# A change to a kernel

A Trainium2 kernel in Tile for eight cores. Each change is traced through the code before it is run; then its result is given, and at the end why.

## The inputs

From the reference program:

~~~python
D_MODEL = 1024
BATCH = 1
SEQ = 256
DEPTH = 2
HEAD_DIM = 64
ROPE_THETA = 10000.0
Q_BLOCK = 128
NORM_EPS = 1e-6
NEG_INF = -1e30
NSA_HEADS = 8
NSA_GROUPS = 2
NSA_HPG = NSA_HEADS // NSA_GROUPS
CMP_LEN = 32
CMP_STRIDE = 16
CMP_HIDDEN = 256
SEL_LEN = 64
SEL_TOPN = 16
WINDOW = 512
FORCE_SCORE = 1e4
RET_HEADS = 4
RET_QK_DIM = 64
RET_V_DIM = 128
RET_CHUNK = 128
FOX_HEADS = 8
D_FF = 2816
N_EXPERTS = 8
TOP_K = 2
D_FF_EXPERT = 3584
N_DENSE = (DEPTH + 1) // 2
N_MOE = DEPTH // 2
NSA_Q = NSA_HEADS * HEAD_DIM
NSA_KV = NSA_GROUPS * HEAD_DIM
RET_QK = RET_HEADS * RET_QK_DIM
RET_V = RET_HEADS * RET_V_DIM
FOX_W = FOX_HEADS * HEAD_DIM
IN_SPLITS = (NSA_Q, NSA_KV, NSA_KV, NSA_KV, NSA_KV, NSA_KV, NSA_KV, 3 * NSA_HEADS,
             RET_QK, RET_QK, RET_V, RET_V,
             FOX_W, FOX_W, FOX_W, FOX_HEADS,
             3 * D_MODEL)
D_IN = sum(IN_SPLITS)
kernel_name = 'hybrid_nsa_retention_fox_moe_block'
_drawn_inputs = setup_float32
def setup_float32(seed: int = 0) -> dict:
    key = jax.random.key(0)
    keys = iter(jax.random.split(key, 32))
    def nrm(shape, scale):
        return jax.random.normal(next(keys), shape, jnp.float32) * scale
    D = D_MODEL
    L_dh = CMP_LEN * HEAD_DIM
    return {
        'x': nrm((BATCH, SEQ, D), 1.0),
        'c': nrm((BATCH, D), 1.0),
        'ada_w': nrm((DEPTH, D, 6 * D), 0.5 * D ** -0.5),
        'ada_b': nrm((DEPTH, 6 * D), 0.02),
        'norm_mix': 1.0 + nrm((DEPTH, D), 0.02),
        'norm_ffn': 1.0 + nrm((DEPTH, D), 0.02),
        'w_in': nrm((DEPTH, D, D_IN), D ** -0.5),
        'cmp_k_pe': nrm((DEPTH, CMP_LEN, HEAD_DIM), 0.1),
        'cmp_k_w1': nrm((DEPTH, L_dh, CMP_HIDDEN), L_dh ** -0.5),
        'cmp_k_w2': nrm((DEPTH, CMP_HIDDEN, HEAD_DIM), CMP_HIDDEN ** -0.5),
        'cmp_v_pe': nrm((DEPTH, CMP_LEN, HEAD_DIM), 0.1),
        'cmp_v_w1': nrm((DEPTH, L_dh, CMP_HIDDEN), L_dh ** -0.5),
        'cmp_v_w2': nrm((DEPTH, CMP_HIDDEN, HEAD_DIM), CMP_HIDDEN ** -0.5),
        'fox_f_bias': 3.0 + nrm((DEPTH, FOX_HEADS), 0.5),
        'w_read_nsa': nrm((DEPTH, NSA_Q, D), NSA_Q ** -0.5),
        'w_read_ret': nrm((DEPTH, RET_V, D), RET_V ** -0.5),
        'w_read_fox': nrm((DEPTH, FOX_W, D), FOX_W ** -0.5),
        'w_out': nrm((DEPTH, D, D), D ** -0.5),
        'ffn_w1': nrm((N_DENSE, D, D_FF), D ** -0.5),
        'ffn_w3': nrm((N_DENSE, D, D_FF), D ** -0.5),
        'ffn_w2': nrm((N_DENSE, D_FF, D), D_FF ** -0.5),
        'router_w': nrm((N_MOE, D, N_EXPERTS), D ** -0.5),
        'moe_w1': nrm((N_MOE, N_EXPERTS, D, D_FF_EXPERT), D ** -0.5),
        'moe_w3': nrm((N_MOE, N_EXPERTS, D, D_FF_EXPERT), D ** -0.5),
        'moe_w2': nrm((N_MOE, N_EXPERTS, D_FF_EXPERT, D), D_FF_EXPERT ** -0.5),
        'final_norm': 1.0 + nrm((D,), 0.02),
    }
def setup_float32(seed=0):
    import zlib
    import numpy as np
    out = dict(_drawn_inputs(seed))
    spreads = {}
    factors = {'norm_mix': 4.91,
     'norm_ffn': 3.58,
     'cmp_k_pe': 8.0,
     'cmp_k_w2': 2.843,
     'cmp_v_pe': 6.912,
     'final_norm': 2.804}
    for name, (base, spread) in spreads.items():
        noise = np.random.default_rng([zlib.crc32(name.encode()), seed]).standard_normal(out[name].shape)
        drawn = base * np.exp(spread * noise) if base else spread * noise
        out[name] = __import__('jax').numpy.asarray(drawn.astype(out[name].dtype))
    for name, factor in factors.items():
        out[name] = (out[name] * factor).astype(out[name].dtype)
    return out
def setup_inputs():
    return {k: jnp.asarray(v).astype(jnp.bfloat16) for k, v in setup_float32(0).items()}
~~~

## The kernel

This version passes the check below. Parts that the changes do not touch are left out, as marked.

~~~python
import math
import numpy as np
import ml_dtypes
import concourse.bass as bass
from concourse import mybir
BF = mybir.dt.bfloat16
F32 = mybir.dt.float32
H = mybir.dt.float16
U16 = mybir.dt.uint16
ALU = mybir.AluOpType
ACTF = mybir.ActivationFunctionType
AX = mybir.AxisListType
AXES = ("core_a", "core_b", "hbm")
GROUPS = [list(range(8))]
EPS = 1e-6
NEG = -1e30
TMW = 352
CAP = 64
NCH = 14
PW = 262
def input_shard_spec():
    return {
# ... lines 23 to 40 left out
def _tables():
# ... lines 42 to 62 left out
    ang = np.arange(256, dtype=np.float64)[None, :] * np.tile(inv, 4)[:, None]
# ... lines 64 to 84 left out
def kernel(tc, ins, outs):
    nc = tc.nc
    pe, dve, act, pool, sp = nc.tensor, nc.vector, nc.scalar, nc.gpsimd, nc.sync
    T = {k: nc.inline_tensor(v, name="tab_" + k) for k, v in _tables().items()}
    pid = nc.partition_id()
    ORDERED = {pe.engine, dve.engine, act.engine}
    SYNC = mybir.DependencyInfo(mybir.DependencyClass.Sync, mybir.DependencyReason.DATA)
# ... lines 92 to 97 left out
    ):
# ... lines 99 to 101 left out
        def load(out, in_, split=1):
            n = out.shape[1]
            for q in range(split):
                z = slice(q * n // split, (q + 1) * n // split)
                i = sp.dma_start(out=out if split == 1 else out[:, z], in_=in_ if split == 1 else in_[:, z])
                if len(_chain) >= _depth[0]:
                    tc.add_manual_dep(i.ins, _chain[-_depth[0]].ins.name, SYNC, reason="pace")
                _chain.append(i)
        CB = 12288
        OFF = {"ada": 0, "f13": CB, "f2": 23552}
        o_ = 29696
        for nm, n in (("TM", TMW), ("KV", 128), ("A", 128), ("B", 128), ("C", 128), ("E", 64)):
            OFF[nm], o_ = o_, o_ + 16 * n
        for nm, n in (("k1", 8192), ("v1", 8192), ("k2", 256), ("v2", 256), ("RG", 2048), ("MG", 6144), ("rd", 2048), ("rr", 1024), ("wo", 2048)):
            OFF[nm], o_ = o_, o_ + n
        RING = (o_ + 31) // 32 * 32
        assert RING >= 6 * CB
        def wt(nm, shape, l):
            return rp.tile(shape, BF, name=f"{nm}_{l}", offset=OFF[nm])
        def PS(dt=F32):
            _cnt[0] += 1
            w = 512 if dt == F32 else 1024
            return pp.tile([128, w], dt, name=f"ps{_cnt[0]}", tag="ps")
        def mm(out, lhsT, rhs, start, stop):
            return pe.matmul(out, lhsT=lhsT, rhs=rhs, start=start, stop=stop)
        def warm(n):
            p = PS()
            for _ in range(n):
                mm(p[:, 0:256], identb, identb_t[:, 2:4, :], True, True)
        def tt_(name="t"):
            return tp.tile([128, 257], F32, name=name, tag="t", bufs=4)
        def rab(name="rab"):
            return tp.tile([128, 256], F32, name=name, tag="rab", bufs=4)
        rows = cp.tile([128, 128], BF, name="rows")
        nc.gpsimd.memset(rows[:], 0.0)
        ada = [None, None]
        def load_ada(l):
            w = wt("ada", [128, 8, 768], l)
            for h in range(2):
                load(
                    w[:, :, h * 384 : (h + 1) * 384],
                    ins["ada_w"][l, :, h * 384 : (h + 1) * 384].rearrange("(k p) f -> p k f", p=128),
                    2,
                )
            ada[l] = w
        sp.dma_start(out=rows[0:8, :], in_=ins["c"][0, :].rearrange("(k p) -> k p", p=128))
        identb_t = cp.tile([128, 4, 128], BF, name="cbt")
        sp.dma_start(out=identb_t[:], in_=T["cb"][:, :, :])
        load_ada(0)
        identb, cmask, _, onesb = (identb_t[:, k, :] for k in range(4))
# ... lines 152 to 160 left out
        xs = cp.tile([128, 2, 128], BF, name="xs")
        act.dma_start(out=xs[:], in_=ins["x"][0].rearrange("(j p) d -> p j d", p=128))
        identf = cp.tile([128, 128], F32, name="identf")
        act.dma_start(out=identf[:], in_=T["identf"][:, :])
        identh_t = cp.tile([128, 128], H, name="identh")
        act.dma_start(out=identh_t[:], in_=T["ch"][:, :])
        identh = identh_t[:]
        Rmf = cp.tile([128, 128], F32, name="Rmf")
        cs = cp.tile([128, 4, 256], F32, name="cs")
        U = cp.tile([128, 256], H, name="U")
        iota1 = cp.tile([128, 256], H, name="iota1")
        cmt = cp.tile([128, 2, 16], F32, name="cm")
        dec = cp.tile([128, 256], F32, name="dec")
        fb = cp.tile([128, 2], BF, name="fb")
        rw = cp.tile([128, 8, 8], BF, name="rw")
        def load_tables():
            load(cs[:], T["cs"][:, :, :])
            load(Rmf[:], T["Rm"][:, :])
            load(U[:], T["U"][:, :])
            load(fb[:], ins["fox_f_bias"][:, :].rearrange("l o -> o l").to_broadcast([128, 2]))
        def load_tables2():
            load(cmt[:], T["cm"][:, :, :])
            load(dec[:], T["dec"][bass.ds(pid * 128, 128), :])
        nhalf = cp.tile([128, 2], F32, name="nhalf")
# ... lines 185 to 187 left out
        colsb = cp.tile([128, 128], BF, name="colsb")
        dve.tensor_copy(colsb[:], rt[:, 0:128])
        cols = cp.tile([128, 32], F32, name="cols")
# ... lines 191 to 194 left out
        xT = ap.tile([128, 256], F32, name="xT", tag="xT", bufs=2)
        dve.tensor_copy(xT[:], xp[:, 0:256])
        th = tp.tile([128, 8], F32, name="thc")
        act.activation(th[:], cols[:, 0:8], ACTF.Tanh, scale=0.5)
        sc2 = tp.tile([128, 8], F32, name="sc2")
        dve.scalar_tensor_tensor(sc2[:], in0=th[:], scalar=1.0, in1=cols[:, 0:8], op0=ALU.add, op1=ALU.mult)
        scb = cp.tile([128, 8], H, name="scb")
        dve.tensor_scalar(scb[:], in0=sc2[:], scalar1=0.5, scalar2=None, op0=ALU.mult)
        _ag = [0]
        def allgather(mine, w, pool_=None, tag=None, bufs=1):
            _ag[0] += 1
            ev = (pool_ or ap).tile([128, 8, w], H, name=f"ev{_ag[0]}", tag=tag or f"ev{_ag[0]}", bufs=bufs)
            with tc.collective(replica_groups=GROUPS, shared_outs=[ev[:]], sems=1) as cc:
                (recv,) = cc.sems
                inc = cc.remote_dma_broadcast_einops(
                    ev[:].bitcast(U16), mine.bitcast(U16), remote_sem=recv, repeat="R p f -> S p R f"
                )
                cc.wait_inc(recv, inc, acquire=[ev[:]])
            return ev
        mods, shs = [None, None], [None, None]
        def mod_mm(l, mine):
            w = ada[l]
            p = PS()
            for j in range(6):
                for k in range(8):
                    mm(p[:, j : j + 1], w[:, k, j * 128 : (j + 1) * 128], scb[:, k : k + 1], k == 0, k == 7)
            dve.tensor_tensor(mine.bitcast(F32), in0=p[:, 0:6], in1=cols[:, 8 + 6 * l : 14 + 6 * l], op=ALU.add)
        def mod_fin(l, ev):
            g = cp.tile([128, 48], F32, name="modg")
            dve.tensor_copy(g[:].rearrange("p (r c) -> p r c", c=6), ev.bitcast(F32))
            m = cp.tile([128, 8], F32, name=f"mod{l}")
# ... lines 226 to 230 left out
            sh = cp.tile([128, 2, 8], H, name=f"sh{l}")
            dve.tensor_copy(sh[:, 0, :], g[:, 0:8])
            dve.tensor_tensor(sh[:, 1, :], in0=g[:, 0:8], in1=sh[:, 0, :], op=ALU.subtract)
            sh2 = cp.tile([128, 8], F32, name=f"shf{l}")
            dve.tensor_copy(sh2[:], g[:, 24:32])
            mods[l], shs[l] = m, (sh, sh2)
        modp = cp.tile([128, 12], H, name="modp")
        mod_mm(0, modp[:])
        mod_fin(0, allgather(modp[:], 12, cp)[:])
        def send_x(x, gsc, sh, low=False):
            w = PW + 258 if low else PW
            pay = ap.tile([128, w], H, name=f"pay{_ag[0]}", tag="pay")
            sq = tp.tile([128, 256], BF, name="sq")
# ... lines 244 to 260 left out
        def get_rstd(ev):
            ss = tp.tile([128, 2], F32, name="ss")
            dve.tensor_reduce(
                ss[:], in_=ev[:, :, 258:262].bitcast(F32).rearrange("p r j -> p j r"), axis=AX.X, op=ALU.add
            )
            v = tp.tile([128, 2], F32, name="var")
            dve.tensor_scalar(v[:], in0=ss[:], scalar1=1.0 / 1024, scalar2=EPS, op0=ALU.mult, op1=ALU.add)
            r = tp.tile([128, 2], F32, name="rstd", bufs=2)
            pool.tensor_tensor(r[:], in0=v[:], in1=nhalf[:], op=ALU.pow)
            return r
        def rstd_row(r):
            p = PS()
            for j in range(2):
                mm(p[:, j * 128 : (j + 1) * 128], r[:, j : j + 1].to_broadcast([128, 128]), identf[:], True, True)
            rx = tp.tile([128, 257], F32, name="rx")
            pool.memset(rx[:, 256:257], 1.0)
            act.copy(rx[:, 0:256], p[:, 0:256])
            return rx
        W = {}
        def load_in(l):
# ... lines 281 to 283 left out
            def new(nm, n):
                W[nm] = wt(nm, [128, 8, n], l)
                return W[nm]
            def ld(w, c, s, n):
                load(w[:, :, c : c + n], src[l, :, s].rearrange("(k p) f -> p k f", p=128), 1 if n < 128 else 2)
            w = new("KV", 128)
# ... lines 290 to 339 left out
        def mixing(l, ev, x, m):
            w = dict(W)
            sh = shs[l][0]
            TM = w["TM"]
            def wcol(nm, c=0):
                return lambda k: w[nm][:, k, c : c + 128]
            def proj(lhs, low=False, lo=0):
                p = PS()
                for k in range(8):
                    mm(p[lo:128, 0:257], lhs(k), ev[:, k, 0:257], k == 0, k == 7 and not low)
                if low:
                    for k in range(8):
                        mm(p[lo:128, 0:257], lhs(k), ev[:, k, PW : PW + 257], False, k == 7)
                return p
            def evac(p, rx, lo=0):
                t = tt_()
                dve.tensor_tensor(t[lo:128], in0=p[lo:128, 0:257], in1=rx[lo:128], op=ALU.mult)
                return t
            half = bass.ds((pid % 2) * 128, 128)
            def tmbias():
                bp = PS()
                for k in range(8):
                    mm(bp[:, 0:TMW], sh[:, 0, k : k + 1].to_broadcast([128, 128]), TM[:, k, :], k == 0, False)
                    mm(bp[:, 320:TMW], sh[:, 1, k : k + 1].to_broadcast([128, 128]), TM[:, k, 320:TMW], False, k == 7)
                b = tp.tile([128, TMW], F32, name="btm")
                act.copy(b[:], bp[:, 0:TMW])
                return b
            r = get_rstd(ev)
            vt = ap.tile([128, 2, 320], H, name=f"vt{l}", tag="vt")
            zg = tp.tile([128, 2, 32], F32, name="zg")
            def tmproj(j):
                p = PS()
                for k in range(8):
                    mm(p[:, 0:TMW], ev[:, k, j * 128 : (j + 1) * 128], TM[:, k, :], k == 0, False)
                    mm(p[:, 320:TMW], ev[:, k, PW + j * 128 : PW + (j + 1) * 128], TM[:, k, 320:TMW], False, k == 7)
                return p
            def zgate(j, p):
                dve.scalar_tensor_tensor(
                    zg[:, j, :], in0=p[:, 320:352], scalar=r[:, j : j + 1], in1=bias_tm[:, 320:352], op0=ALU.mult, op1=ALU.add
                )
            def vtok(j, p):
                dve.scalar_tensor_tensor(
                    vt[:, j, :], in0=p[:, 0:320], scalar=r[:, j : j + 1], in1=bias_tm[:, 0:320], op0=ALU.mult, op1=ALU.add
                )
            def rot(t, z):
                p = PS()
                mm(p[z, 0:257], Rmf[z, z], t[z, :], True, True)
                return p
            def rope_a(t, c, z):
                a = rab("ra")
                act.activation(a[z], t[z, 0:256], ACTF.Identity, bias=t[z, 256:257])
                pool.tensor_tensor(a[z], in0=a[z], in1=cs[z, c, :], op=ALU.mult)
                return a
            def rope_s(p, z):
                rbs = tp.tile([128, 1], F32, name="rbs", bufs=2)
                act.copy(rbs[z], p[z, 256:257])
                return rbs
            def rope_b(p, rbs, c, z):
                b = rab("rb")
                dve.scalar_tensor_tensor(b[z], in0=p[z, 0:256], scalar=rbs[z], in1=cs[z, c + 1, :], op0=ALU.add, op1=ALU.mult)
                return b
            def rope_o(a, b, nm, eng, z):
                o = tp.tile([128, 256], F32, name="q" + nm)
                eng.tensor_tensor(o[z], in0=a[z], in1=b[z], op=ALU.add)
                return o
            al, hi_ = slice(0, 128), slice(64, 128)
            def split(dst, src, n):
                dve.tensor_copy(dst[:, :, 0:n], src)
                dve.tensor_tensor(dst[:, :, n : 2 * n], in0=src, in1=dst[:, :, 0:n], op=ALU.subtract)
            def pairs(src, h0, nm, eng):
                x2 = tp.tile([128, 2, 256], H, name="x2" + nm)
# ... lines 411 to 419 left out
                else:
                    eng.tensor_tensor(x2[oth, 1, 1:256], in0=src[z, 1:256], in1=x2[own, 0, 0:255], op=ALU.subtract)
                    first = tp.tile([128, 1], H, name="first")
# ... lines 423 to 425 left out
            def hid_bias(nm, peoff):
                p = PS()
                for ht in range(2):
                    for j in range(16):
                        mm(p[:, ht : ht + 1], w[nm + "1"][:, j, ht * 128 : ht * 128 + 128], colsb[:, peoff + j : peoff + j + 1], j == 0, j == 15)
                b = tp.tile([128, 2], F32, name="hbias" + nm)
                act.copy(b[:], p[:, 0:2])
                return b
            def hid_mm(x2, nm):
                h = PS()
                for ht in range(2):
                    for j in range(16):
                        mm(h[:, ht * 32 : ht * 32 + 30], w[nm + "1"][:, j, ht * 128 : ht * 128 + 128], x2[:, :, 2 * j : 2 * j + 225 : 16], j == 0, j == 15)
                return h
            def hid_a(h, nm, hb_):
                hp = h[:, 0:64].rearrange("p (t n) -> p t n", n=32)
                lo = tp.tile([128, 2, 15], F32, name="cl" + nm)
                act.copy(lo[:], hp[:, :, 15:30])
                hv = tp.tile([128, 2, 15], F32, name="ch" + nm)
                for ht in range(2):
                    dve.scalar_tensor_tensor(
                        hv[:, ht], in0=hp[:, ht, 0:15], scalar=hb_[:, ht : ht + 1], in1=lo[:, ht], op0=ALU.add, op1=ALU.add
                    )
                t = tp.tile([128, 2, 15], F32, name="ct" + nm)
                act.activation(t[:], hv[:], ACTF.Tanh, scale=0.5)
                return hv, t
            def hid_b(hvt, nm):
                hv, t = hvt
                u = tp.tile([128, 2, 15], F32, name="cu" + nm)
                dve.scalar_tensor_tensor(u[:], in0=t[:], scalar=1.0, in1=hv[:], op0=ALU.add, op1=ALU.mult)
                f = tp.tile([128, 2, 15], F32, name="cf" + nm)
                dve.tensor_scalar(f[:], in0=u[:], scalar1=0.5, scalar2=None, op0=ALU.mult)
                s = tp.tile([128, 2, 30], H, name="cs" + nm)
                split(s, f[:], 15)
                return s
            def scores(q, k, fox=False):
                S = PS()
                mm(S[:, 0:128], q[:, 0:128], k[:, 0:128], True, False)
                mm(S[:, 128:384], q[:, 128:256], k[:, 0:256], False, False)
                if fox:
                    for h in range(2):
                        mm(S[:, 0:128], lneg[:, h, 0:1].to_broadcast([128, 128]), U[:, 0:128], False, False)
                        mm(S[:, 128:384], lneg[:, h, 0:1].to_broadcast([128, 128]), U[:, 0:256], False, False)
                        mm(S[:, 256:384], lneg[:, h, 1:2].to_broadcast([128, 128]), U[:, 0:128], False, False)
                mm(S[:, 0:128], identb, cmask, False, False)
                mm(S[:, 256:384], identb, cmask, False, True)
                return S
            def smax(S):
                mx = tp.tile([128, 2], F32, name="mx", bufs=2)
                dve.reduce_max(mx[:, 0:1], in_=S[:, 0:128], axis=AX.X)
                dve.reduce_max(mx[:, 1:2], in_=S[:, 128:384], axis=AX.X)
                nm = tp.tile([128, 2], F32, name="nm", bufs=2)
                dve.tensor_scalar(nm[:], in0=mx[:], scalar1=-0.125, scalar2=None, op0=ALU.mult)
                return nm
            def sexp(S, nm):
                P = tp.tile([128, 384], H, name="P", bufs=3)
                sm = tp.tile([128, 2], F32, name="sm", bufs=3)
                act.activation(P[:, 0:128], S[:, 0:128], ACTF.Exp, bias=nm[:, 0:1], scale=0.125, accum_out=sm[:, 0:1])
                act.activation(P[:, 128:384], S[:, 128:384], ACTF.Exp, bias=nm[:, 1:2], scale=0.125, accum_out=sm[:, 1:2])
                return P, sm
            def diag(sm, g, eng=dve):
                rc = tp.tile([128, 2], F32, name="rc", bufs=2)
                dve.reciprocal(rc[:], sm[:])
                if g is not None:
                    rg_ = tp.tile([128, 2], F32, name="rgt", bufs=2)
                    eng.tensor_tensor(rg_[:], in0=rc[:], in1=gate[:, :, g], op=ALU.mult)
                    rc = rg_
                D = tp.tile([128, 2, 128], H, name="D", bufs=2)
                for j in range(2):
                    eng.tensor_scalar(D[:, j, :], in0=identh, scalar1=rc[:, j : j + 1], scalar2=None, op0=ALU.mult)
                return D
            def ptrans(P, D):
                PT = PS()
                mm(PT[:, 0:128], P[:, 0:128], D[:, 0, :], True, True)
                mm(PT[:, 128:256], P[:, 128:256], D[:, 1, :], True, True)
                mm(PT[:, 256:384], P[:, 256:384], D[:, 1, :], True, True)
                return PT
            def ptcopy(PT):
                pt = tp.tile([128, 384], H, name="pt", bufs=2)
                act.copy(pt[:], PT[:, 0:384])
                return pt
            def values(pt, v, O, first, last):
                mm(O[:, 0:256], v[:, 0, :], pt[:, 0:256], first, False)
                mm(O[:, 128:256], v[:, 1, :], pt[:, 256:384], False, last)
# ... lines 510 to 530 left out
            bk = pairs(kv, 0, "k", dve)
            bv = pairs(kv, 64, "v", pool)
            sA = rope_s(rA, al)
            zgate(0, pT0)
# ... lines 535 to 537 left out
            vtok(0, pT0)
            if not early:
                hbk = hid_bias("k", 32 + l * 32)
            hk_ = hid_mm(bk, "k")
# ... lines 542 to 546 left out
            bB = rope_b(rB, sB, 2, al)
            if not early:
                hbv = hid_bias("v", 48 + l * 32)
            hv_ = hid_mm(bv, "v")
# ... lines 551 to 557 left out
            fz = tp.tile([128, 2], F32, name="fz")
            dve.tensor_scalar(
                fz[:], in0=zg[:, :, 24:32][:, :, bass.ds(pid, 1)].rearrange("p j o -> p (j o)"), scalar1=fb[:, l : l + 1], scalar2=None, op0=ALU.add
            )
            fabs = tp.tile([128, 2], F32, name="fabs")
            dve.scalar_tensor_tensor(fabs[:], in0=fz[:], scalar=-1.0, in1=fz[:], op0=ALU.mult, op1=ALU.max)
            gz = tp.tile([128, 2, 3], F32, name="gz")
            dve.tensor_copy(
                gz[:], zg[:, :, 0:24].rearrange("p j (g h) -> p j g h", h=8)[:, :, :, bass.ds(pid, 1)].rearrange("p j g o -> p j (g o)")
            )
            gth = tp.tile([128, 2, 3], F32, name="gth")
            fe = tp.tile([128, 2], F32, name="fe")
            act.activation(fe[:], fabs[:], ACTF.Exp, scale=-1.0)
            act.activation(gth[:], gz[:], ACTF.Tanh, scale=0.5)
            fl = tp.tile([128, 2], F32, name="fl")
            act.activation(fl[:], fe[:], ACTF.Ln, bias=1.0)
            fmin = tp.tile([128, 2], F32, name="fmin")
            dve.tensor_scalar(fmin[:], in0=fz[:], scalar1=0.0, scalar2=None, op0=ALU.min)
            kcp = PS()
            for ht in range(2):
                for q in range(2):
                    mm(kcp[0:64, 0:15], w["k2"][:, ht, :], hk[:, ht, q * 15 : q * 15 + 15], ht + q == 0, ht + q == 2)
            kc = tp.tile([64, 15], F32, name="kc")
# ... lines 581 to 585 left out
            vc = tp.tile([15, 64], H, name="vc")
            dve.tensor_copy(vc[:], vcp[0:15, 0:64])
            pE = proj(lambda k: w["E"][:, k, :], False, 64)
            Sc = PS()
            for j in range(2):
# ... lines 591 to 596 left out
            aE = tp.tile([128, 128], F32, name="aE")
# ... lines 598 to 600 left out
            fd = tp.tile([128, 2], F32, name="fd")
            dve.tensor_tensor(fd[:], in0=fl[:], in1=fmin[:], op=ALU.subtract)
            ln8 = tp.tile([128, 2], F32, name="ln8")
            dve.tensor_scalar(ln8[:], in0=fd[:], scalar1=8.0, scalar2=None, op0=ALU.mult)
            lneg = tp.tile([128, 2, 2], H, name="lneg")
            dve.tensor_copy(lneg[:, 0, :], ln8[:])
            dve.tensor_tensor(lneg[:, 1, :], in0=ln8[:], in1=lneg[:, 0, :], op=ALU.subtract)
            gate = tp.tile([128, 2, 3], F32, name="gate")
            dve.tensor_scalar(gate[:], in0=gth[:], scalar1=0.5, scalar2=0.5, op0=ALU.mult, op1=ALU.add)
            sc = tp.tile([128, 2, 15], F32, name="sc")
            dve.tensor_tensor(sc[:], in0=Sc[:, 0:32].rearrange("p (j n) -> p j n", n=16)[:, :, 0:15], in1=cmt[:, :, 0:15], op=ALU.add)
            cmx = tp.tile([128, 2], F32, name="cmx")
            dve.reduce_max(cmx[:], in_=sc[:], axis=AX.X)
            sd = tp.tile([128, 2, 15], F32, name="sd")
            dve.tensor_tensor(sd[:], in0=sc[:], in1=cmx[:].unsqueeze(2).to_broadcast([128, 2, 15]), op=ALU.subtract)
            Pc = tp.tile([128, 2, 15], F32, name="Pc")
            act.activation(Pc[:], sd[:], ACTF.Exp, scale=0.125)
            Sfox = scores(qA[64:128], kB[64:128], fox=True)
            Dsel = diag(Psel[1], 1, pool)
            tC = evac(pC, rx)
            rC = rot(tC, al)
# ... lines 622 to 629 left out
            bE = tp.tile([128, 128], F32, name="bE")
            dve.scalar_tensor_tensor(bE[hi_], in0=rE[hi_, half], scalar=sE[hi_], in1=cs[hi_, 1, half], op0=ALU.add, op1=ALU.mult)
            qE = tp.tile([128, 128], F32, name="qE")
# ... lines 633 to 635 left out
            I = PS()
            for kh in range(2):
                mm(I[:, kh * 128 : kh * 128 + 128], kC[hi_, kh * 128 : kh * 128 + 128], qE[hi_], True, True)
            csm = tp.tile([128, 2], F32, name="csm")
            dve.reduce_sum(csm[:], in_=Pc[:], axis=AX.X)
            crc = tp.tile([128, 2], F32, name="crc")
            dve.reciprocal(crc[:], csm[:])
            crg = tp.tile([128, 2], F32, name="crg")
            dve.tensor_tensor(crg[:], in0=crc[:], in1=gate[:, :, 0], op=ALU.mult)
            crv = tp.tile([128, 2], F32, name="crv")
            dve.tensor_tensor(crv[:], in0=crg[:], in1=cmt[:, :, 15], op=ALU.mult)
            Pn = tp.tile([128, 2, 15], H, name="Pn")
# ... lines 648 to 651 left out
            for j in range(2):
                mm(PTc[0:15, j * 128 : (j + 1) * 128], Pn[:, j, :], identh, True, True)
            mwin = smax(Swin)
            Pwin = sexp(Swin, mwin)
            im = tp.tile([128, 256], H, name="im")
            dve.tensor_tensor(im[:], in0=I[:, 0:256], in1=dec[:], op=ALU.mult)
            Dfox = diag(Pfox[1], None, pool)
            ptc = tp.tile([15, 256], H, name="ptc")
            act.copy(ptc[:], PTc[0:15, 0:256])
# ... lines 661 to 667 left out
            st = tp.tile([128, 6], F32, name="bst")
            dve.bn_stats(st[:], o[:, 0:128])
            mv = tp.tile([128, 2], F32, name="mv")
            dve.bn_aggr(mv[:], st[:])
            ve = tp.tile([128, 1], F32, name="ve")
            dve.tensor_scalar(ve[:], in0=mv[:, 1:2], scalar1=EPS, scalar2=None, op0=ALU.add)
            rs = tp.tile([128, 1], F32, name="rrs")
            pool.tensor_tensor(rs[:], in0=ve[:], in1=nhalf[:, 0:1], op=ALU.pow)
            PTwin = ptrans(Pwin[0], Dwin)
            ptwin = ptcopy(PTwin)
# ... lines 678 to 680 left out
            pay = ap.tile([128, 384], H, name=f"payo{l}", tag="payo")
            tF = evac(pF, rx)
            hb = tp.tile([128, 1], F32, name="hb", bufs=2)
            dve.tensor_scalar(hb[:], in0=tF[:, 256:257], scalar1=0.5, scalar2=None, op0=ALU.mult)
            zF = tp.tile([128, 128], F32, name="zF")
            dve.tensor_scalar(zF[:], in0=tF[:, half], scalar1=0.5, scalar2=hb[:], op0=ALU.mult, op1=ALU.add)
            hF = tp.tile([128, 128], F32, name="hF")
            act.activation(hF[:], zF[:], ACTF.Tanh)
            oc = tp.tile([128, 128], H, name="oc")
            dve.tensor_scalar(oc[:], in0=o[:, 0:128], scalar1=mv[:, 0:1], scalar2=rs[:], op0=ALU.subtract, op1=ALU.mult)
            values(ptwin, vt[:, :, 64:128], On[0:64], False, True)
            OrT = PS()
            mm(OrT[:, 0:128], oc[:], identh, True, True)
            sF = tp.tile([128, 128], F32, name="sF")
            dve.scalar_tensor_tensor(sF[:], in0=hF[:], scalar=1.0, in1=zF[:], op0=ALU.add, op1=ALU.mult)
            act.copy(pay[64:128, 0:256], Of[64:128, 0:256])
            act.copy(pay[0:64, 0:256], On[0:64, 0:256])
            dve.tensor_tensor(pay[:, 256:384], in0=OrT[:, 0:128], in1=sF[:], op=ALU.mult)
            evo = allgather(pay[:], 384, tag="evo")
            pM += [proj(wcol("MG", 128 * j)) for j in (1, 2)]
            mg = ap.tile([128, 268], H, name=f"mgd{l}", tag="mgd")
# ... lines 702 to 704 left out
            G = tp.tile([128, 3, 256], F32, name="G")
            for j in range(3):
                t = evac(pM[j], rx)
                hb = tp.tile([128, 1], F32, name="hb", bufs=2)
                dve.tensor_scalar(hb[:], in0=t[:, 256:257], scalar1=0.5, scalar2=None, op0=ALU.mult)
                act.activation(G[:, j, :], t[:, 0:256], ACTF.Tanh, bias=hb[:], scale=0.5)
                if j:
                    dve.tensor_scalar(G[:, j - 1, :], in0=G[:, j - 1, :], scalar1=0.5, scalar2=0.5, op0=ALU.mult, op1=ALU.add)
# ... lines 713 to 736 left out
            xn = ap.tile([128, 256], F32, name=f"xm{l}", tag="xT", bufs=2)
# ... lines 738 to 746 left out
        for q in range(2):
            load(f13[:, :, q, :], ins["ffn_w1" if q == 0 else "ffn_w3"][0].rearrange("(k p) f -> p k f", p=128), 4)
        load_ada(1)
        f2 = wt("f2", [128, 8, 3, 128], 0)
        w2v = ins["ffn_w2"][0].rearrange("(r u) f -> u r f", u=352)
        for t in range(3):
            n = 128 if t < 2 else 96
            load(f2[0:n, :, t, :], w2v[t * 128 : t * 128 + n])
        with tc.manual_schedule(engines=ORDERED):
            x1, evm = mixing(0, ev, xT, m)
        ev = send_x(x1, m[:, 7:8], m[:, 3:4])
        load_in(1)
        load_read(1)
        load(iota1[:], T["io"][:, :])
        load(rw[:], ins["router_w"][0].rearrange("(k p) e -> p k e", p=128))
        w13v = [ins[n][0, 0].rearrange("(k p) f -> p k f", p=128) for n in ("moe_w1", "moe_w3")]
        w2m = ins["moe_w2"][0, 0].rearrange("(t p) f -> p t f", p=128)
        def load_chunk(off, c, nm="mc", ld=load):
            w1 = rp.tile([128, 2, 8, 256], BF, name=f"{nm}1_{c}", offset=off)
            w2 = rp.tile([128, 2, 1024], BF, name=f"{nm}2_{c}", offset=off + 8192)
            for q in range(2):
                ld(w1[:, q], w13v[q][:, :, c * 256 : c * 256 + 256], 2)
            ld(w2[:], w2m[:, 2 * c : 2 * c + 2, :], 2)
            return w1, w2
        NR = 4
        slots = [RING + i * CB for i in range(NR)] + [i * CB for i in range(6)]
        chunks = [load_chunk(slots[c], c) for c in range(NR + 1)]
        with tc.manual_schedule(engines=ORDERED):
            warm(14)
            r = get_rstd(ev)
            rx = None
            evu = [ap.tile([128, 8, 256], H, name=f"evu{t}", tag="e4", bufs=3) for t in range(3)]
            us = []
            for t in range(3):
                n = 128 if t < 2 else 96
                ts = []
                for q in range(2):
                    p = PS()
                    for k in range(8):
                        mm(p[0:n, 0:257], f13[:, k, q, t * 128 : t * 128 + n], ev[:, k, 0:257], k == 0, k == 7)
                    if rx is None:
                        rx = rstd_row(r)
                    s = tt_("ft")
                    dve.tensor_tensor(s[0:n], in0=p[0:n, 0:257], in1=rx[0:n], op=ALU.mult)
                    ts.append(s)
                    if q == 0:
                        hb = tp.tile([128, 1], F32, name="hb", bufs=2)
                        dve.tensor_scalar(hb[0:n], in0=s[0:n, 256:257], scalar1=0.5, scalar2=None, op0=ALU.mult)
                        z = rab("fz")
                        act.activation(z[0:n], s[0:n, 0:256], ACTF.Identity, bias=hb[0:n], scale=0.5)
                        h = rab("fh")
                        act.activation(h[0:n], z[0:n], ACTF.Tanh)
                a = tt_("fa")
                dve.scalar_tensor_tensor(a[0:n, 0:256], in0=h[0:n], scalar=1.0, in1=z[0:n], op0=ALU.add, op1=ALU.mult)
                u = ap.tile([128, 256], H, name=f"fu{t}")
                if n < 128:
                    pool.memset(u[n:128], 0.0)
                dve.scalar_tensor_tensor(u[0:n], in0=ts[1][0:n, 0:256], scalar=ts[1][0:n, 256:257], in1=a[0:n, 0:256], op0=ALU.add, op1=ALU.mult)
                us.append(u)
            mod_fin(1, evm[:, :, 256:268])
            with tc.collective(replica_groups=GROUPS, shared_outs=[e[:] for e in evu], sems=3) as cc:
                incs = [
                    cc.remote_dma_broadcast_einops(
# ... lines 810 to 817 left out
            for t in range(3):
                n = 128 if t < 2 else 96
                for k in range(8):
                    mm(p[:, 0:256], f2[0:n, k, t, :], evu[t][0:n, k, :], t == 0 and k == 0, t == 2 and k == 7)
            x2 = ap.tile([128, 256], F32, name="x2", tag="xT", bufs=2)
            dve.scalar_tensor_tensor(x2[:], in0=p[:, 0:256], scalar=m[:, 5:6], in1=x1[:], op0=ALU.mult, op1=ALU.add)
        chunks += [load_chunk(slots[NR + 1], NR + 1)]
        m = mods[1]
        ev = send_x(x2, m[:, 6:7], m[:, 0:1], True)
        with tc.manual_schedule(engines=ORDERED):
            x3, _ = mixing(1, ev, x2, m)
        ev = send_x(x3, m[:, 7:8], m[:, 3:4], True)
        chunks += [load_chunk(slots[c], c) for c in range(NR + 2, 10)]
        chunks += [load_chunk(slots[c - 10], c) for c in range(10, NCH)]
        r = get_rstd(ev)
        lb = PS()
# ... lines 834 to 836 left out
        lbs = tp.tile([128, 8], F32, name="lbs")
        act.copy(lbs[:], lb[:, 0:8])
        gw = tp.tile([128, 2], F32, name="gw")
        mk = tp.tile([128, 2], H, name="mk")
        mkf = tp.tile([128, 2], F32, name="mkf")
        for j in range(2):
# ... lines 843 to 846 left out
            lg = tp.tile([128, 8], F32, name="lg", bufs=2)
            dve.scalar_tensor_tensor(lg[:], in0=p[:, 0:8], scalar=r[:, j : j + 1], in1=lbs[:], op0=ALU.mult, op1=ALU.add)
            m8 = tp.tile([128, 8], F32, name="m8", bufs=2)
            dve.max(m8[:], lg[:])
            own = lg[:, bass.ds(pid, 1)]
            dve.tensor_tensor(mkf[:, j : j + 1], in0=own, in1=m8[:, 1:2], op=ALU.is_ge)
            dd = tp.tile([128, 2], F32, name="dd", bufs=2)
            dve.tensor_tensor(dd[:, 0:1], in0=own, in1=m8[:, 0:1], op=ALU.subtract)
            dve.tensor_tensor(dd[:, 1:2], in0=m8[:, 1:2], in1=m8[:, 0:1], op=ALU.subtract)
            ee = tp.tile([128, 2], F32, name="ee", bufs=2)
            act.activation(ee[:], dd[:], ACTF.Exp)
            de = tp.tile([128, 1], F32, name="de", bufs=2)
            dve.tensor_scalar(de[:], in0=ee[:, 1:2], scalar1=1.0, scalar2=None, op0=ALU.add)
            r8 = tp.tile([128, 1], F32, name="r8", bufs=2)
            dve.reciprocal(r8[:], de[:])
            em = tp.tile([128, 1], F32, name="em", bufs=2)
# ... lines 863 to 871 left out
        pos = tp.tile([128, 3], F32, name="pos")
        dve.tensor_copy(pos[:], pc[:, 0:3])
        cnti = tp.tile([128, 1], mybir.dt.int32, name="cnti")
        dve.tensor_copy(cnti[:], pos[:, 2:3])
        Dg = tp.tile([128, 2, 128], H, name="Dg")
        for j in range(2):
            dve.tensor_scalar(Dg[:, j, :], in0=identh, scalar1=gw[:, j : j + 1], scalar2=None, op0=ALU.mult)
        ht = ap.tile([128, 2, 1024], H, name="ht", tag="e4", bufs=3)
        for j in range(2):
            p = PS(H)
            for k in range(8):
                pe.transpose(p[:, k * 128 : (k + 1) * 128], ev[:, k, j * 128 : (j + 1) * 128], identh)
            if j == 0:
                act.activation(ht[:, j, :], p[:], ACTF.Copy, scale=r[:, j : j + 1])
            else:
                dve.tensor_scalar(ht[:, j, :], in0=p[:], scalar1=r[:, j : j + 1], scalar2=None, op0=ALU.mult)
        sh2 = shs[1][1]
        x3s = ap.tile([128, 2, 256], H, name="x3s")
        pool.tensor_copy(x3s[:, 0, :], x3[:])
        pool.tensor_tensor(x3s[:, 1, :], in0=x3[:], in1=x3s[:, 0, :], op=ALU.subtract)
        Dg2 = tp.tile([128, 128], H, name="Dg2")
        pool.tensor_scalar(Dg2[:], in0=identh, scalar1=m[:, 5:6], scalar2=None, op0=ALU.mult)
        fp_ = PS()
        mm(fp_[:, 0:128], cols[:, 24:25].to_broadcast([128, 128]), identf[:], True, True)
        fnb = tp.tile([128, 128], F32, name="fnb")
        act.copy(fnb[:], fp_[:, 0:128])
        part = ap.tile([128, 8, 256], H, name="part", tag="e4", bufs=3)
        def expert(s0, n, get, first):
            sel = tp.tile([128, 2, CAP], H, name="sel", tag="sel")
            for j in range(2):
                dve.tensor_scalar(
                    sel[:, j, 0:n], in0=iota1[:, s0 : s0 + n], scalar1=pos[:, j : j + 1], scalar2=mkf[:, j : j + 1],
                    op0=ALU.is_equal, op1=ALU.mult,
                )
            hg = tp.tile([128, 8, CAP], H, name="hg", tag="hg")
            for q in range(2):
# ... lines 908 to 912 left out
                dve.tensor_tensor(
                    hg[:, 4 * q : 4 * q + 4, 0:n],
                    in0=p[:, 0 : 4 * n].rearrange("p (k n) -> p k n", n=n),
                    in1=sh2[:, 4 * q : 4 * q + 4].unsqueeze(2).to_broadcast([128, 4, n]),
# ... lines 917 to 921 left out
            sg = tp.tile([128, 256], H, name="sg", tag="sg")
            act.copy(sg[0:n], sp_[0:n, 0:256])
            acc = [PS(), PS()]
            def down(c, u, w2):
                for t in range(2):
                    for d in range(2):
                        mm(acc[d][0:n], u[:, t, 0:n], w2[:, t, d * 512 : (d + 1) * 512], c == 0 and t == 0, c == NCH - 1 and t == 1)
            prev = None
            for c in range(NCH):
                w1, w2 = get(c)
                p = PS()
                for q in range(2):
                    for t in range(2):
                        o_ = (2 * q + t) * n
                        for k in range(8):
                            mm(p[:, o_ : o_ + n], w1[:, q, k, t * 128 : t * 128 + 128], hg[:, k, 0:n], k == 0, k == 7)
                h = tp.tile([128, 2 * CAP], F32, name="eh", tag="eh", bufs=2)
                act.activation(h[:, 0 : 2 * n], p[:, 0 : 2 * n], ACTF.Silu)
                u = tp.tile([128, 2, CAP], H, name="eu", tag="eu", bufs=2)
                dve.tensor_tensor(
                    u[:, :, 0:n], in0=p[:, 2 * n : 4 * n].rearrange("p (t n) -> p t n", n=n),
                    in1=h[:, 0 : 2 * n].rearrange("p (t n) -> p t n", n=n), op=ALU.mult,
                )
                if prev is not None:
                    down(*prev)
                prev = (c, u, w2)
            down(*prev)
            ob = ap.tile([128, 1024], H, name="ob", tag="evo")
            act.copy(ob[0:n, 0:512], acc[0][0:n])
            dve.tensor_copy(ob[0:n, 512:1024], acc[1][0:n])
            for q in range(4):
                p = PS()
                for k in range(2):
                    kk = 2 * q + k
                    mm(p[:, k * 256 : (k + 1) * 256], ob[0:n, kk * 128 : (kk + 1) * 128], sg[0:n], True, True)
                dst = part[:, 2 * q : 2 * q + 2, :]
                src = p[:].rearrange("p (k c) -> p k c", k=2)
                if not first:
                    dve.tensor_tensor(dst, in0=src, in1=dst, op=ALU.add)
                elif q % 2 == 0:
# ... lines 962 to 964 left out
        expert(0, CAP, lambda c: chunks[c], True)
        count = nc.values_load(cnti[0:1, 0:1], min_val=0, max_val=256)
        with tc.If(count > CAP):
            for b, s0 in enumerate(range(CAP, 256, CAP)):
                def again(c, b=b):
                    return load_chunk(slots[c % 2], c, f"mx{b}", lambda o, i, n: sp.dma_start(out=o, in_=i))
                expert(s0, min(CAP, 256 - s0), again, False)
        red = ap.tile([128, 8, 256], H, name="red", tag="e4", bufs=3)
        with tc.collective(replica_groups=GROUPS, shared_outs=[red[:]], sems=1) as cc:
            (recv,) = cc.sems
            inc = cc.remote_dma_broadcast_einops(red[:], part[:], remote_sem=recv, rearrange="R P S F -> S P R F")
            cc.wait_inc(recv, inc, acquire=[red[:]])
        warm(8)
        p = PS()
        pay = ap.tile([128, 260], H, name="payf", tag="pay")
        for j in range(2):
            jc = slice(j * 128, (j + 1) * 128)
            for q in range(2):
                mm(p[:, jc], x3s[:, q, jc], identh, q == 0, False)
            for k in range(8):
                mm(p[:, jc], red[:, k, jc], Dg2[:], False, k == 7)
            sq = tp.tile([128, 128], F32, name="sqf", tag="sq")
            act.activation(sq[:], p[:, jc], ACTF.Square, accum_out=pay[:, 256 + 2 * j : 258 + 2 * j].bitcast(F32))
            dve.tensor_tensor(pay[:, jc], in0=p[:, jc], in1=fnb[:], op=ALU.mult)
        ev = allgather(pay[:], 260, tag="evo")
        ss = tp.tile([128, 2], F32, name="ss")
        dve.tensor_reduce(ss[:], in_=ev[:, :, 256:260].bitcast(F32).rearrange("p r j -> p j r"), axis=AX.X, op=ALU.add)
        v = tp.tile([128, 2], F32, name="var")
        dve.tensor_scalar(v[:], in0=ss[:], scalar1=1.0 / 1024, scalar2=EPS, op0=ALU.mult, op1=ALU.add)
        r = tp.tile([128, 2], F32, name="rstd", bufs=2)
        pool.tensor_tensor(r[:], in0=v[:], in1=nhalf[:], op=ALU.pow)
        o = ap.tile([128, 2, 1024], BF, name="o", tag="evx")
        for j in range(2):
            ov = o[:, j, :].rearrange("p (r d) -> p r d", r=8)
            iv = ev[:, :, j * 128 : (j + 1) * 128]
            act.activation(ov[:, 0:3], iv[:, 0:3], ACTF.Copy, scale=r[:, j : j + 1])
            dve.tensor_scalar(ov[:, 3:8], in0=iv[:, 3:8], scalar1=r[:, j : j + 1], scalar2=None, op0=ALU.mult)
            (sp, act)[j].dma_start(out=outs[0][0, j * 128 : (j + 1) * 128, :], in_=o[:, j, :])
~~~

## The check

Each version is built for the chip and then run in the instruction-level simulator with its race detector on. The run must end, and the outputs must be finite and agree with the reference within bounds. A version can fail by a data race, a semaphore race, a deadlock, NaN or inf, wrong values, a read of memory that it has not written, or a refusal by the build. The simulator fills memory that was never written with NaN and refuses most reads of bytes that still belong to an earlier tile. Tile gives a tile its slot at its first write; tiles of one tag take their slots in the order in which the code first writes them, while other ready work may be reordered; a deadlock over slots is found when the kernel is built. The race detector takes semaphore waits and drains, with what follows from them, as order. Queue order serves between TensorE's matmuls and transposes, except in the row-tile case below; on another engine it does not order a compute instruction's write after an earlier compute instruction's read, whatever the distance. It also counts as data races, when nothing orders them, two engines on one PSUM bank and 32-partition quadrant, reads included; two matmuls from different row tiles of one tiling mode into one bank and quadrant; and two Pool instructions in which different Q7 cores both read or both write the same 16 partitions, the cores being counted from each operand's start partition. A wait on an engine's compute instruction covers its earlier compute instructions. Most reads of SBUF or PSUM bytes last written under another tensor's name are refused, padding included.

## Change 1, to the kernel above

~~~diff
--- before.py
+++ after.py
@@ -761,12 +761,12 @@
         load(rw[:], ins["router_w"][0].rearrange("(k p) e -> p k e", p=128))
         w13v = [ins[n][0, 0].rearrange("(k p) f -> p k f", p=128) for n in ("moe_w1", "moe_w3")]
         w2m = ins["moe_w2"][0, 0].rearrange("(t p) f -> p t f", p=128)
-        def load_chunk(off, c, nm="mc", ld=load):
-            w1 = rp.tile([128, 2, 8, 256], BF, name=f"{nm}1_{c}", offset=off)
-            w2 = rp.tile([128, 2, 1024], BF, name=f"{nm}2_{c}", offset=off + 8192)
+        def load_chunk(off, c):
+            w1 = rp.tile([128, 2, 8, 256], BF, name=f"mc1_{c}", offset=off)
+            w2 = rp.tile([128, 2, 1024], BF, name=f"mc2_{c}", offset=off + 8192)
             for q in range(2):
-                ld(w1[:, q], w13v[q][:, :, c * 256 : c * 256 + 256], 2)
-            ld(w2[:], w2m[:, 2 * c : 2 * c + 2, :], 2)
+                load(w1[:, q], w13v[q][:, :, c * 256 : c * 256 + 256], 2)
+            load(w2[:], w2m[:, 2 * c : 2 * c + 2, :], 2)
             return w1, w2
         NR = 4
         slots = [RING + i * CB for i in range(NR)] + [i * CB for i in range(6)]
@@ -896,7 +896,7 @@
         fnb = tp.tile([128, 128], F32, name="fnb")
         act.copy(fnb[:], fp_[:, 0:128])
         part = ap.tile([128, 8, 256], H, name="part", tag="e4", bufs=3)
-        def expert(s0, n, get, first):
+        def gather(s0, n):
             sel = tp.tile([128, 2, CAP], H, name="sel", tag="sel")
             for j in range(2):
                 dve.tensor_scalar(
@@ -921,31 +921,27 @@
                 mm(sp_[0:n, j * 128 : (j + 1) * 128], sel[:, j, 0:n], Dg[:, j, :], True, True)
             sg = tp.tile([128, 256], H, name="sg", tag="sg")
             act.copy(sg[0:n], sp_[0:n, 0:256])
-            acc = [PS(), PS()]
-            def down(c, u, w2):
+            return hg, sg
+        def up(n, hg, w1):
+            p = PS()
+            for q in range(2):
                 for t in range(2):
-                    for d in range(2):
-                        mm(acc[d][0:n], u[:, t, 0:n], w2[:, t, d * 512 : (d + 1) * 512], c == 0 and t == 0, c == NCH - 1 and t == 1)
-            prev = None
-            for c in range(NCH):
-                w1, w2 = get(c)
-                p = PS()
-                for q in range(2):
-                    for t in range(2):
-                        o_ = (2 * q + t) * n
-                        for k in range(8):
-                            mm(p[:, o_ : o_ + n], w1[:, q, k, t * 128 : t * 128 + 128], hg[:, k, 0:n], k == 0, k == 7)
-                h = tp.tile([128, 2 * CAP], F32, name="eh", tag="eh", bufs=2)
-                act.activation(h[:, 0 : 2 * n], p[:, 0 : 2 * n], ACTF.Silu)
-                u = tp.tile([128, 2, CAP], H, name="eu", tag="eu", bufs=2)
-                dve.tensor_tensor(
-                    u[:, :, 0:n], in0=p[:, 2 * n : 4 * n].rearrange("p (t n) -> p t n", n=n),
-                    in1=h[:, 0 : 2 * n].rearrange("p (t n) -> p t n", n=n), op=ALU.mult,
-                )
-                if prev is not None:
-                    down(*prev)
-                prev = (c, u, w2)
-            down(*prev)
+                    o_ = (2 * q + t) * n
+                    for k in range(8):
+                        mm(p[:, o_ : o_ + n], w1[:, q, k, t * 128 : t * 128 + 128], hg[:, k, 0:n], k == 0, k == 7)
+            h = tp.tile([128, 2 * CAP], F32, name="eh", tag="eh", bufs=2)
+            act.activation(h[:, 0 : 2 * n], p[:, 0 : 2 * n], ACTF.Silu)
+            u = tp.tile([128, 2, CAP], H, name="eu", tag="eu", bufs=2)
+            dve.tensor_tensor(
+                u[:, :, 0:n], in0=p[:, 2 * n : 4 * n].rearrange("p (t n) -> p t n", n=n),
+                in1=h[:, 0 : 2 * n].rearrange("p (t n) -> p t n", n=n), op=ALU.mult,
+            )
+            return u
+        def down(n, acc, u, w2, first, last):
+            for t in range(2):
+                for d in range(2):
+                    mm(acc[d][0:n], u[:, t, 0:n], w2[:, t, d * 512 : (d + 1) * 512], first and t == 0, last and t == 1)
+        def scatter(n, sg, acc, first):
             ob = ap.tile([128, 1024], H, name="ob", tag="evo")
             act.copy(ob[0:n, 0:512], acc[0][0:n])
             dve.tensor_copy(ob[0:n, 512:1024], acc[1][0:n])
@@ -962,30 +958,54 @@
                     act.copy(dst, src)
                 else:
                     dve.tensor_copy(dst, src)
-        expert(0, CAP, lambda c: chunks[c], True)
+        hg, sg = gather(0, CAP)
+        acc = [PS(), PS()]
+        prev = None
+        for c in range(NCH):
+            u = up(CAP, hg, chunks[c][0])
+            if prev is not None:
+                down(CAP, acc, prev[0], prev[1], c == 1, False)
+            prev = (u, chunks[c][1])
+        down(CAP, acc, prev[0], prev[1], False, True)
+        scatter(CAP, sg, acc, True)
         count = nc.values_load(cnti[0:1, 0:1], min_val=0, max_val=256)
         with tc.If(count > CAP):
             for b, s0 in enumerate(range(CAP, 256, CAP)):
-                def again(c, b=b):
-                    return load_chunk(slots[c % 2], c, f"mx{b}", lambda o, i, n: sp.dma_start(out=o, in_=i))
-                expert(s0, min(CAP, 256 - s0), again, False)
+                n = min(CAP, 256 - s0)
+                hg, sg = gather(s0, n)
+                accx = rp.tile([128, 2, 512], F32, name=f"accx{b}", offset=slots[4])
+                pool.memset(accx[:], 0.0)
+                with tc.For_i(0, NCH // 2, 1) as i:
+                    for z in range(2):
+                        w1 = rp.tile([128, 2, 8, 256], BF, name=f"mx1_{b}_{z}", offset=slots[z])
+                        w2 = rp.tile([128, 2, 1024], BF, name=f"mx2_{b}_{z}", offset=slots[z] + 8192)
+                        for q in range(2):
+                            sp.dma_start(out=w1[:, q], in_=w13v[q][:, :, bass.ds(i * 512 + z * 256, 256)])
+                        sp.dma_start(out=w2[:], in_=w2m[:, bass.ds(i * 4 + z * 2, 2), :])
+                        accp = [PS(), PS()]
+                        down(n, accp, up(n, hg, w1), w2, True, True)
+                        for d in range(2):
+                            dve.tensor_tensor(accx[0:n, d], in0=accp[d][0:n], in1=accx[0:n, d], op=ALU.add)
+                scatter(n, sg, [accx[:, d] for d in range(2)], False)
         red = ap.tile([128, 8, 256], H, name="red", tag="e4", bufs=3)
         with tc.collective(replica_groups=GROUPS, shared_outs=[red[:]], sems=1) as cc:
             (recv,) = cc.sems
             inc = cc.remote_dma_broadcast_einops(red[:], part[:], remote_sem=recv, rearrange="R P S F -> S P R F")
             cc.wait_inc(recv, inc, acquire=[red[:]])
+        fin = [PS(), PS()]
+        for j in range(2):
+            for q in range(2):
+                mm(fin[j][:, 0:128], x3s[:, q, j * 128 : (j + 1) * 128], identh, q == 0, False)
         warm(8)
-        p = PS()
         pay = ap.tile([128, 260], H, name="payf", tag="pay")
         for j in range(2):
             jc = slice(j * 128, (j + 1) * 128)
-            for q in range(2):
-                mm(p[:, jc], x3s[:, q, jc], identh, q == 0, False)
+            p = fin[j][:, 0:128]
             for k in range(8):
-                mm(p[:, jc], red[:, k, jc], Dg2[:], False, k == 7)
+                mm(p, red[:, k, jc], Dg2[:], False, k == 7)
             sq = tp.tile([128, 128], F32, name="sqf", tag="sq")
-            act.activation(sq[:], p[:, jc], ACTF.Square, accum_out=pay[:, 256 + 2 * j : 258 + 2 * j].bitcast(F32))
-            dve.tensor_tensor(pay[:, jc], in0=p[:, jc], in1=fnb[:], op=ALU.mult)
+            act.activation(sq[:], p, ACTF.Square, accum_out=pay[:, 256 + 2 * j : 258 + 2 * j].bitcast(F32))
+            dve.tensor_tensor(pay[:, jc], in0=p, in1=fnb[:], op=ALU.mult)
         ev = allgather(pay[:], 260, tag="evo")
         ss = tp.tile([128, 2], F32, name="ss")
         dve.tensor_reduce(ss[:], in_=ev[:, :, 256:260].bitcast(F32).rearrange("p r j -> p j r"), axis=AX.X, op=ALU.add)
~~~

### Trace

1. Hunks in order.
 - `load_chunk` loses `nm` and `ld`; it still uses `rp` at `off` and `off + 8192`, names `mc1_{c}`/`mc2_{c}`.
 - `expert` is split into `gather` (tags `sel`, `hg`, `sg`, one or more `PS`), `up` (one `PS`, tags `eh`, `eu`), `down` (banks `acc[0]`, `acc[1]`) and `scatter` (`ob` under tag `evo`, `part`).
 - The first pass is written out with `chunks`.
 - The overflow pass becomes a `tc.For_i(0, NCH // 2, 1)` inside the `tc.If`, with new tiles `accx{b}` at `slots[4]`, `mx1_{b}_{z}` and `mx2_{b}_{z}` at `slots[0]` and `slots[1]`, plus dynamic DRAM slices.
 - The final sum moves from one `PS` to two, `fin[0]` and `fin[1]`, with the residual matmuls before `warm(8)`.

2. `load_chunk` callers. The remaining calls are `load_chunk(slots[c], c)`, `load_chunk(slots[NR + 1], NR + 1)` and `load_chunk(slots[c - 10], c)`, all with two arguments. The only caller with four was `again`, which is removed. The names are the former defaults, so this part builds the same DMAs in the same pacing chain.

3. First pass, chaining of `down`. At c = 0, `up` runs and `prev` becomes (u0, w2 of chunk 0). At c = 1, `up` of chunk 1 runs, then `down(..., c == 1, False)` gives `first` True for chunk 0; the start flag is set only at t = 0, once in each of the two banks. At c = 7, `down` handles chunk 6 with first False. At c = 13 it handles chunk 12. The closing `down(..., False, True)` handles chunk 13 and stops at t = 1. These are the flags that the old `c == 0 and t == 0` and `c == NCH - 1 and t == 1` produced. The two `acc` tiles are first written after the `up` tiles of c = 0 and c = 1, as in the old body. `eu` has `bufs=2`: at c = 2 the third `u` needs the slot of u0, whose reader `down` of chunk 0 is already earlier in the code. No cycle arises.

4. Does `up` keep its bank legal? With n = 64 the four groups occupy columns 0..63, 64..127, 128..191 and 192..255 of one bank. Each group finishes its eight matmuls before the next start clears the bits; the Trainium skill's PSUM page says that a start clears bits and not data, so finished groups keep their values. `act.activation` and `dve.tensor_tensor` read that bank, and Tile tracks the bank between engines.

5. Shapes of the overflow pass. `range(64, 256, 64)` gives s0 = 64, 128, 192, so n = 64 each time and b = 0, 1, 2. `iota1[:, s0:s0+n]` ends at 256. A core with `count` at 64 or less skips all of it; a core above 64 runs three passes, where passes beyond its count select nothing and add zeros. `gather` has `ht`, `pos`, `mkf` and `Dg` from outside as before. Its middle lines are left out, but they sat in `expert` with the same parameter names `s0` and `n`.

6. Memory of the new tiles. `accx` is 2·512·4 = 4096 bytes at offset `slots[4]` = 0. `mx1` is 2·8·256·2 = 8192 bytes and `mx2` 2·1024·2 = 4096, filling CB = 12288 exactly in slots 0 and 1. So `accx` lies over the first half of `mc1_4`, and the `mx` tiles over chunks 10 and 11. Who still reads those? `up(CAP, hg, chunks[4][0])`, `chunks[10]` and `chunks[11]` are all read in the first pass, earlier in the code, and their releases depend on those matmuls. No later line reads `chunks`. Slot 4 is not reused by chunks 10 to 13, which take slots 0 to 3. Writers meet released tiles.

7. Who writes `accx` before the first read? `pool.memset(accx[:], 0.0)` covers all 128 partitions and both halves under its own name. GpSimd may write SBUF. The first read is the DVE add in trip i = 0, z = 0, a cross-engine dependency that Tile turns into a wait. For b = 1, the memset of `accx1` follows `scatter`'s `act.copy` and `dve.tensor_copy` of `accx0` at the same bytes; those are the last accesses and gate the release.

8. Loop by hand. Trip 0, z = 0: columns `i * 512 + z * 256` = 0..255, rows of `w2m` `i * 4 + z * 2` = 0..1. z = 1: columns 256..511, rows 2..3. Trip 3: z = 0 gives 1536..1791 and rows 12..13, which is chunk 6. Trip 6, z = 1: 3072 + 256 = 3328..3583 and rows 26..27. D_FF_EXPERT is 3584 = 28·128, so both ends are exact and the 14 chunks are each met once. The registers affect only a DRAM offset, a form already used for `T["dec"]`.

9. Does the second trip overwrite weights that are still read? `mx1_{b}_0` is rewritten by DMA in trip 1 after matmuls of trip 0 read it. The default back edge is a drain and an all-engine barrier, so those matmuls have finished. The same barrier covers the loop-carried read and write of `accx` on DVE. Within a trip, z = 1 reads what z = 0 wrote on the same engine; Tile tracks the tile and adds what is needed.

10. PSUM in the loop. Per trip there are two `up` tiles and four `accp` tiles. `down(n, accp, up(...), w2, True, True)` starts each bank at t = 0 and stops at t = 1; d = 0 and d = 1 are separate tiles, so no start clears another group. First writes run `up` tile, `accp[0]`, `accp[1]`, then z = 1. Each is consumed by DVE or ACT work that does not depend on a later `PS`, so slot waits resolve.

11. Operand legality. `dve.tensor_tensor(accx[0:n, d], in0=accp[d][0:n], in1=accx[0:n, d])` has one PSUM input and one SBUF input, F32 out, exact in-place overlap. In `scatter`, `acc[0][0:n]` slices the [128, 512] view to [64, 512], matching `ob[0:n, 0:512]`; both sources are SBUF now, legal for ACT and DVE. Only partitions 0..63 are read, all written.

12. A loop inside a conditional resets semaphores while peers may already be at the `red` collective. Could a peer's ready signal or data be lost? The printed lines put the collective after the `If`, with its own `sems=1`, and the loop holds no collective. How the builder separates these semaphores from the reset set cannot be seen, and the Trainium skill does not say; it is left as a residual risk rather than a finding.

13. Do hanging sends or loads cross the loop? All chunk loads are waited on by matmuls of the first pass, and `sg` and `hg` are written before the loop and keep their tiles until `scatter` and the last `up`.

14. The `fin` hunk. `x3s` is written by Pool well before, and `identh` and `x3s` are both fp16. For each j, q = 0 starts its own bank, q = 1 adds, then the eight `red` matmuls add with stop at k = 7. `warm(8)` writes a third `PS` tile, hence another bank, so its starts do not clear `fin`. The open groups are in different banks. ACT and DVE both read `fin[j]`'s bank, and Tile serialises them, as its bank tracking covers any pair of engines. `pay` is still filled at 0..255 and 256..259.

15. Numbers. Overflow sums are now added in fp32 on DVE instead of inside PSUM, which changes only rounding order.

16. Weighing. No step found a fault. The riskiest new access is the dynamic loop's rewriting of `mx1_{b}_{z}` and `accx`, closed by the back-edge barrier and the full `memset`; nesting the loop in the `If` beside a remote collective leaves some doubt. The forecast is that the version passes.

Verdict before the run: it passes the check (chance of passing: 72 in 100).

### Result

The version passed the check.

## Why change 1 passed

A near version deadlocked:

~~~text
concourse.bass_interp.DeadlockException: Deadlock detected!
Tile ps137_3016 (needed by I-3011, BassTileConditionalBlock from kernel.py::976) is waiting for a slot of tag 'ps' of pool 'ps' (bufs=8); only 1 of that tag's slots is held (by ps136_2992), but this control-flow block can't start until as many are free as its body uses.
If the tiles on a line above must be live at the same time, raise bufs= for their tag or give some of them another tag.
Core 0, ins I-3501, InstRemoteDMABroadcastHostgenTriggerAnt from kernel.py::997 deadlocked waiting for instruction I-3485, InstTensorTensor from kernel.py::956 to complete in instruction I-3501
[cut]
~~~

From that version to this one:

~~~diff
--- before.py
+++ after.py
@@ -969,8 +969,4 @@
         down(CAP, acc, prev[0], prev[1], False, True)
         scatter(CAP, sg, acc, True)
-        fin = PS()
-        for j in range(2):
-            for q in range(2):
-                mm(fin[:, j * 128 : (j + 1) * 128], x3s[:, q, j * 128 : (j + 1) * 128], identh, q == 0, False)
         count = nc.values_load(cnti[0:1, 0:1], min_val=0, max_val=256)
         with tc.If(count > CAP):
@@ -997,14 +993,18 @@
             inc = cc.remote_dma_broadcast_einops(red[:], part[:], remote_sem=recv, rearrange="R P S F -> S P R F")
             cc.wait_inc(recv, inc, acquire=[red[:]])
+        fin = [PS(), PS()]
+        for j in range(2):
+            for q in range(2):
+                mm(fin[j][:, 0:128], x3s[:, q, j * 128 : (j + 1) * 128], identh, q == 0, False)
         warm(8)
-        p = fin
         pay = ap.tile([128, 260], H, name="payf", tag="pay")
         for j in range(2):
             jc = slice(j * 128, (j + 1) * 128)
+            p = fin[j][:, 0:128]
             for k in range(8):
-                mm(p[:, jc], red[:, k, jc], Dg2[:], False, k == 7)
+                mm(p, red[:, k, jc], Dg2[:], False, k == 7)
             sq = tp.tile([128, 128], F32, name="sqf", tag="sq")
-            act.activation(sq[:], p[:, jc], ACTF.Square, accum_out=pay[:, 256 + 2 * j : 258 + 2 * j].bitcast(F32))
-            dve.tensor_tensor(pay[:, jc], in0=p[:, jc], in1=fnb[:], op=ALU.mult)
+            act.activation(sq[:], p, ACTF.Square, accum_out=pay[:, 256 + 2 * j : 258 + 2 * j].bitcast(F32))
+            dve.tensor_tensor(pay[:, jc], in0=p, in1=fnb[:], op=ALU.mult)
         ev = allgather(pay[:], 260, tag="evo")
         ss = tp.tile([128, 2], F32, name="ss")
~~~

The place most easily broken is a `ps` tile kept open across `tc.If(count > CAP)`. The deciding rule comes from the message: the block "can't start until as many are free as its body uses". Pool `ps` has `bufs=8`, and one held slot blocked it, so the body claims all eight.

In the near version `fin = PS()` was written before the `If`, and its last readers come after `red`. `PS` numbers its tiles in the order of its calls: `ps137` is a tile of the block and `ps136` is held before the block starts, so `ps136_2992` is the last `PS()` before the `If`, which is this `fin`. The block waited for its slot; the collective waited for `InstTensorTensor` I-3485 of line 956, which by the numbering of the diffs is `scatter`'s add into `part`, inside the block; `fin` could be released only after `red`. That is a cycle. Here `fin = [PS(), PS()]` stands after the `If`, and tiles of one tag are first written in code order, so `fin` takes no slot before the block's tiles; every earlier printed `PS` tile can be consumed without anything after the `If`.

The second difference prevents another fault, not run because the build stopped first. With both halves in one bank, the `q == 0` start of j = 1 clears the j = 0 bits (the Trainium skill's PSUM page), so the first `red` matmul of j = 0 would overwrite its residual. Here `fin[0]` and `fin[1]` are separate banks; the kernel before the change shared one bank but finished j = 0 before starting j = 1.

On a chip. No chip run of this version is shown, and a pass in the simulator leaves that open.

The trace in hindsight. The forecast was right. Step 14 closed one real risk: two open groups lie "in different banks". The other was not reached: step 10 counts two `up` and four `accp` tiles per trip, but never asks which `ps` slots are held when the `If` begins, and step 14 does not weigh that `fin` is placed after it. Step 16 therefore names the rewriting of `mx1_{b}_{z}` and `accx` as riskiest. The pass answers step 12's doubt about the loop's semaphore resets for the simulator only, and only if some core's `count` exceeded 64, which is not printed. Step 5 took the middle of `gather` on trust, since those lines are left out.

To carry over. When matmuls are moved ahead of a conditional block in Tile, check whether their PSUM tile stays live until work that depends on the block, and count the slots its body needs. If two accumulation groups then stay open together, check that they do not share a bank and quadrant.
